# A change to a kernel

A Trainium2 kernel in Tile. Each change is traced through the code before it is run; then its result is given, and at the end why.

## The inputs

From the reference program:

~~~python
D_MODEL = 1024
BATCH = 1
SEQ = 1024
DEPTH = 1
DEC_BATCH = 8
DEC_SEQ = 1
PAST_LEN = 8192
PAGE_SIZE = 128
GLA_HEADS = 4
GLA_KEY = D_MODEL // 2
GLA_VAL = D_MODEL
GLA_DK = GLA_KEY // GLA_HEADS
GLA_DV = GLA_VAL // GLA_HEADS
GLA_LORA = 16
GLA_TAU = 16.0
GLA_CHUNK = 64
RWKV_HEAD = 64
RWKV_WIDTH = D_MODEL
RWKV_HEADS = RWKV_WIDTH // RWKV_HEAD
RWKV_DECAY_LORA = 64
RWKV_AAA_LORA = 64
RWKV_DECAY_SCALE = 0.606531
GLA_SPLITS = (GLA_KEY, GLA_KEY, GLA_VAL, GLA_VAL, GLA_LORA)
RWKV_SPLITS = (RWKV_WIDTH, RWKV_WIDTH, RWKV_WIDTH, RWKV_WIDTH,
               RWKV_DECAY_LORA, RWKV_AAA_LORA)
GLA_COLS = sum(GLA_SPLITS)
RWKV_COLS = sum(RWKV_SPLITS)
GATE_COLS = 2 * D_MODEL
N_IN = GLA_COLS + RWKV_COLS + GATE_COLS
DEEPNORM_ALPHA = (2.0 * DEPTH) ** 0.25
DEEPNORM_BETA = (8.0 * DEPTH) ** -0.25
LN_EPS = 1e-5
GLA_NORM_EPS = 1e-5
RWKV_GN_EPS = 64e-5
L2_EPS = 1e-12
kernel_name = "gla_rwkv7_gated_hybrid_step"
_drawn_inputs = setup_inputs
def setup_inputs(seed: int = 0) -> dict:
    key = jax.random.key(seed)
    ks = jax.random.split(key, 26)
    nrm = lambda k, shape, s: s * jax.random.normal(k, shape, jnp.float32)
    L = DEPTH
    return {
        "x_prompt": nrm(ks[0], (BATCH, SEQ, D_MODEL), 1.0),
        "x_sample": nrm(ks[1], (DEC_BATCH, DEC_SEQ, D_MODEL), 1.0),
        "state_gla": nrm(ks[2], (L, DEC_BATCH, GLA_HEADS, GLA_DK, GLA_DV), 0.5),
        "state_rwkv": nrm(ks[3], (L, DEC_BATCH, RWKV_HEADS, RWKV_HEAD, RWKV_HEAD), 0.3),
        "state_rwkv_shift": nrm(ks[4], (L, DEC_BATCH, RWKV_COLS), 1.0),
        "w_in": nrm(ks[5], (L, D_MODEL, N_IN), D_MODEL ** -0.5),
        "gla_alpha_w2": nrm(ks[6], (L, GLA_LORA, GLA_KEY), GLA_LORA ** -0.5),
        "gla_alpha_b": nrm(ks[7], (L, GLA_KEY), 0.5),
        "gla_norm_w": 1.0 + nrm(ks[8], (L, GLA_DV), 0.05),
        "rwkv_mu": jax.random.uniform(ks[9], (L, RWKV_COLS), jnp.float32),
        "rwkv_w0": nrm(ks[10], (L, RWKV_WIDTH), 0.5),
        "rwkv_w2": nrm(ks[11], (L, RWKV_DECAY_LORA, RWKV_WIDTH), RWKV_DECAY_LORA ** -0.5),
        "rwkv_a0": nrm(ks[12], (L, RWKV_WIDTH), 0.5),
        "rwkv_a2": nrm(ks[13], (L, RWKV_AAA_LORA, RWKV_WIDTH), RWKV_AAA_LORA ** -0.5),
        "rwkv_k_k": 0.85 + nrm(ks[14], (L, RWKV_WIDTH), 0.05),
        "rwkv_k_a": 1.0 + nrm(ks[15], (L, RWKV_WIDTH), 0.05),
        "rwkv_r_k": nrm(ks[16], (L, RWKV_HEADS, RWKV_HEAD), 0.1),
        "rwkv_lnx_w": 1.0 + nrm(ks[17], (L, RWKV_WIDTH), 0.05),
        "rwkv_lnx_b": nrm(ks[18], (L, RWKV_WIDTH), 0.02),
        "w_up_gla": nrm(ks[19], (L, GLA_VAL, D_MODEL), DEEPNORM_BETA * GLA_VAL ** -0.5),
        "w_up_rwkv": nrm(ks[20], (L, RWKV_WIDTH, D_MODEL), DEEPNORM_BETA * RWKV_WIDTH ** -0.5),
        "w_out": nrm(ks[21], (L, D_MODEL, D_MODEL), DEEPNORM_BETA * D_MODEL ** -0.5),
        "ln_g": 1.0 + nrm(ks[22], (L, D_MODEL), 0.05),
        "ln_b": nrm(ks[23], (L, D_MODEL), 0.02),
    }
def setup_inputs(seed=0):
    import zlib
    import numpy as np
    out = dict(_drawn_inputs(seed))
    spreads = {}
    factors = {'gla_norm_w': 8.0,
     'rwkv_k_k': 4.881,
     'rwkv_r_k': 3.201,
     'rwkv_lnx_w': 8.0,
     'rwkv_lnx_b': 8.0,
     'ln_b': 2.913}
    for name, (base, spread) in spreads.items():
        noise = np.random.default_rng([zlib.crc32(name.encode()), seed]).standard_normal(out[name].shape)
        drawn = base * np.exp(spread * noise) if base else spread * noise
        out[name] = __import__('jax').numpy.asarray(drawn.astype(out[name].dtype))
    for name, factor in factors.items():
        out[name] = (out[name] * factor).astype(out[name].dtype)
    return out
~~~

## The kernel

This version passes the check below. Parts that the changes do not touch are left out, as marked.

~~~python
import math
from contextlib import ExitStack
from types import SimpleNamespace
import numpy as np
import concourse.bass as bass
import concourse.tile as tile
from concourse import mybir
F32 = mybir.dt.float32
F32R = mybir.dt.float32r
I32 = mybir.dt.int32
U8 = mybir.dt.uint8
AF = mybir.ActivationFunctionType
ALU = mybir.AluOpType
AP = bass.AP
PSUM = bass.MemoryType.PSUM
DRAM = bass.MemoryType.DRAM
P = 128
D = 1024
NK = D // P
TP = 1024
NS = 8
T = TP + NS
HT = TP // 2
PASS = [(0, HT + NS, NS, [(0, 260), (260, 260)]), (HT + NS, HT, 0, [(0, 512)])]
GH, GDK, GDV = 4, 128, 256
RH, RN = 16, 64
NPAIR = RH // 2
C = 64
NCH = HT // C
GC = 128
NGC = HT // GC
# ... lines 32 to 34 left out
RCOLS = 4224
NRC = RCOLS // P
OFF_GA = OFF_R + RCOLS
OFF_GB = OFF_GA + D
HALF = HT + NS
# ... lines 40 to 46 stand in the diff
BANKS = {"proj": 2, "big": 2, "cbig": 1, "pch": 2, "pY": 1}
KEEP = 6
AHEAD = 2
HOP = 0.35
TABLE = 1.28
BIAS = 0.3
PRIO = {"evacuate": 1.0, "pair": 0.6, "x": 0.5, "lora": 0.5, "gate": 0.4, "head": 0.3, "w": 0.2, "out": -0.1,
        "state": -0.5}
# ... lines 55 to 60 stand in the diff
LN_EPS = 1e-5
ALPHA = 2.0 ** 0.25
KK_SCALE = 65536.0
CST = {}
_o = 0
# ... lines 66 to 75 left out
PV_W = _o
def constants():
# ... lines 78 to 83 left out
    same = (i[:, None] // RN) == (i[None, :] // RN)
    put("bones", same)
    put("center", np.eye(P) - same / RN)
    s, t = i[:, None] % C, i[None, :] % C
    put("gmask", np.where(i[None, :] < C, s < t, s <= t))
    lev = np.zeros((P, 64 * len(LEVELS)), np.float32)
    for n, m in enumerate(LEVELS):
        ri = np.array([x for x in range(P) if (x // m) % 2 == 1])
        j = i[:, None]
# ... lines 93 to 107 stand in the diff
        extra = len(ins) - 1
# ... lines 109 to 115 stand in the diff
    if name in ("tensor_scalar", "memset"):
        return 0.08 + n / 760
    return 0.1 + n / (300 if name == "tensor_copy" else 456)
class Engine:
    def __init__(self, **handles):
        self._handles = handles
    def __getattr__(self, name):
# ... lines 123 to 139 stand in the diff
    def __init__(self, gen, prio):
# ... lines 141 to 150 stand in the diff
        self.streams = []
        self.idle, self.make, self.home, self.wait = {}, {}, {}, {}
    def buffers(self, tag, bufs, make):
        self.idle[tag], self.make[tag], self.wait[tag] = [0.0] * bufs, make, 0
    def get(self, tag, n=1, keep=0):
        idle = self.idle[tag]
        if keep:
            yield lambda: len(idle) >= n + max(keep, self.wait[tag])
        elif len(idle) < n:
            self.wait[tag] += n
            yield lambda: len(idle) >= n
            self.wait[tag] -= n
        return [self.take(tag) for _ in range(n)] if n > 1 else self.take(tag)
# ... lines 164 to 171 left out
    def free(self, *xs):
        for x in xs:
            n = x.tensor.name
            self.idle[self.home.pop(n)].append(max(self.ready.pop(n)[0], self.read.pop(n, 0.0)))
# ... lines 176 to 187 left out
                return
            if isinstance(x, Op):
                s.op = x
            else:
                s.cond = x
# ... lines 193 to 199 stand in the diff
                    continue
                if by != eng:
                    at += HOP
                elif eng != "P" and x is not op.out:
                    at += 0.13
                t = max(t, at)
            t = max(t, self.read.get(op.out.tensor.name, 0.0))
            end = t + cost + (BIAS if eng == "V" and len(op.ways) > 1 else 0.0)
            if best is None or end < best[0]:
                best = end, t
                op.eng, op.fn, op.cost = eng, fn, cost
        return best[1]
    def run(self):
        while self.streams:
            best, before = None, list(self.streams)
            for s in before:
                self.advance(s)
                if s.op is not None:
                    t = self.start(s.op)
                    key = t - s.prio * (ON_PE if s.op.eng == "P" else 1.0)
                    if s.op.table not in (None, self.table):
                        key += TABLE
                    if best is None or key < best[0]:
                        best = key, t, s
            if best is None:
                assert self.streams != before, "streams wait for one another"
                continue
            _, t, s = best
# ... lines 228 to 234 stand in the diff
                self.nc.scalar.preload_act_table_set(self.table)
# ... lines 236 to 242 stand in the diff
                n = x.tensor.name
                self.read[n] = max(self.read.get(n, 0.0), end)
class Kern(Order):
    def __init__(self, tc, a, o):
        super().__init__(tc.nc)
        self.tc, self.nc, self.a, self.o = tc, tc.nc, a, o
        self.es = ExitStack()
    def pool(self, name, bufs=1, space=None, side=None):
        kw = {}
        if space is not None:
            kw["space"] = space
# ... lines 254 to 256 left out
    def row(self, n=HALF, keep=0):
        x = yield from self.get("row", 1, keep)
        return x[:, :n]
    def rows(self, count, n=HALF):
        xs = yield from self.get("row", count)
        return [x[:, :n] for x in xs]
    def wides(self, count):
        xs = yield from self.get("wide", count)
        return [x[:, :2 * HT] for x in xs]
    def bank(self, tag, shape):
        x = yield from self.get(tag)
        n = 1
        for d in shape[1:]:
            n *= d
        x = x[:shape[0], :n]
        if len(shape) == 3:
            x = x.rearrange("p (a b) -> p a b", b=shape[2])
        elif len(shape) == 4:
            x = x.rearrange("p (a b c) -> p a b c", b=shape[2], c=shape[3])
        return x
    def tr(self, out, x):
        p = x.shape[0]
# ... lines 279 to 282 left out
    def pvec(self, name, j):
        o, w = PV[name]
        return self.pv[:, o + j:o + j + 1]
    def setup(self):
        nc, a = self.nc, self.a
        E = mybir.EngineType
        self.es.enter_context(self.tc.manual_schedule(engines={E.PE, E.Activation, E.DVE, E.Pool, E.SP}))
        cp = self.pool("const")
        wp = self.pool("w", side="left")
        self.dr = self.pool("dr", space=DRAM)
# ... lines 293 to 297 left out
        for tag, (shape, bufs) in SBUF.items():
            self.buffers(tag, bufs, lambda tag=tag, shape=shape, bufs=bufs: r1.tile(shape, F32, name=tag, bufs=bufs))
        for tag, (shape, bufs) in WBUF.items():
            dt = F32 if tag == "wraw" else F32R
            self.buffers(tag, bufs, lambda tag=tag, shape=shape, bufs=bufs, dt=dt: wp.tile(shape, dt, name=tag, bufs=bufs))
# ... lines 303 to 307 left out
        self.cons = cp.tile([P, CST_W], F32, name="cons")
        nc.scalar.dma_start(self.cons, a["cst"])
        self.pv = cp.tile([P, PV_W], F32, name="pv")
        nc.scalar.dma_start(self.pv, a["pv"])
        self.ident = self.cst("ident")
        self.omu = cp.tile([P, NRC], F32, name="omu")
        o = PV["mu"][0]
        nc.vector.tensor_scalar(self.omu, self.pv[:, o:o + NRC], -1.0, 1.0, ALU.mult, ALU.add)
        self.oka = cp.tile([P, 8], F32, name="oka")
        o = PV["ka"][0]
        nc.vector.tensor_scalar(self.oka, self.pv[:, o:o + 8], -1.0, 1.0, ALU.mult, ALU.add)
        self.bias = {}
        for n, v in [("glaeps", GLA_EPS), ("gneps", GN_EPS), ("lneps", LN_EPS), ("one", 1.0),
                     ("kkl", 0.5 * math.log(KK_SCALE))]:
            t = cp.tile([P, 1], F32, name="b_" + n)
            nc.vector.memset(t, v)
            self.bias[n] = t
        dbg = getattr(self, "dbg", {})
        self.o_gla = dbg.get("o_gla", None) or self.dr.tile([D, T], F32, name="o_gla")
        self.o_rwkv = dbg.get("o_rwkv", None) or self.dr.tile([D, T], F32, name="o_rwkv")
# ... lines 328 to 330 left out
        self.lev = cp.tile([P, 64 * len(LEVELS)], F32, name="lev")
        nc.scalar.dma_start(self.lev, a["lev"])
        self.ones = cp.tile([P, P], F32, name="ones")
        nc.vector.memset(self.ones, 1.0)
        self.gw2 = cp.tile([16, GH * GDK], F32, name="w2")
        nc.scalar.dma_start(self.gw2, a["gla_alpha_w2"])
        self.GS = [cp.tile([P, GDV], F32, name=f"GS{h}") for h in range(GH)]
        self.smp = cp.tile([P, 4, NPAIR, NS], F32, name="smp")
        self.RS = self.dr.tile([4, NS, D], F32, name="RS")
        self.WA = self.dr.tile([2, NS, D], F32, name="WA")
        self.tail = cp.tile([P, NS + 1, NRC], F32, name="tail")
        self.carry = cp.tile([P, NRC], F32, name="carry")
        self.shT = cp.tile([P, NRC, NS], F32, name="shT")
        nc.scalar.dma_start(self.shT, a["shiftT"])
# ... lines 345 to 353 stand in the diff
            yield wait
        base, n = PASS[i][:2]
        raws, his, xs = [], [], []
        self.xq.append(xs)
        def high():
            for k in range(NK):
                yield lambda: len(raws) > k
                h = yield from self.get(f"xh{k}")
                yield self.A.copy(h[:, :n], raws[k])
                his.append(h[:, :n])
        def low():
            for k in range(NK):
                yield lambda: len(his) > k
                lo = yield from self.get(f"xl{k}")
                yield self.E.tensor_sub(lo[:, :n], raws[k], his[k].bitcast(F32))
                self.free(raws[k])
                xs.append((his[k], lo[:, :n]))
        self.spawn(high(), PRIO["x"])
        self.spawn(low(), PRIO["x"])
        for k in range(NK):
            raw = yield from self.row(n)
            rows = slice(k * P, (k + 1) * P)
            yield self.S.dma_start(raw, src[k] if isinstance(src, list) else src[rows, base:base + n])
            raws.append(raw)
    def load_w(self):
# ... lines 379 to 381 left out
        def high():
            for n in range(len(todo)):
                yield lambda: len(raws) > n
                hi = yield from self.get("whi")
                yield self.A.copy(hi, raws[n])
                his.append(hi)
        def low():
            for n in range(len(todo)):
                yield lambda: len(his) > n
                lo = yield from self.get("wlo")
                yield self.E.tensor_sub(lo, raws[n], his[n].bitcast(F32))
                self.free(raws[n])
                self.ws.append((his[n], lo))
        self.spawn(high(), PRIO["w"])
        self.spawn(low(), PRIO["w"])
        for src, c0, j in todo:
            raw = yield from self.get("wraw")
# ... lines 399 to 401 left out
    def blocks(self):
        xs = None
        for b in self.plan:
# ... lines 405 to 417 left out
            for tt, (t0, n) in enumerate(tiles):
# ... lines 419 to 421 left out
                for k in range(NK):
                    yield lambda: len(xs) > k
                    hi, lo = (x[:, k % 4 * P:k % 4 * P + P] for x in w[k // 4])
# ... lines 425 to 451 left out
    def gla_head(self, c, h, rows, g):
        a, n, A, V, E, S_ = self.a, c.n, self.A, self.V, self.E, self.S
# ... lines 454 to 466 left out
        yield A.activation(al, al, AF.Exp, scale=-1.0)
        yield A.activation(al, al, AF.Ln, bias=self.bias["one"])
# ... lines 469 to 476 left out
        yield A.activation(al, al, AF.Exp, scale=1.0 / 16.0)
# ... lines 478 to 507 left out
        S = self.GS[h] if c.i else None
        def vk(x):
            s = slice(x * P, (x + 1) * P)
            pt = yield from self.bank("big", [P, 3 * P])
# ... lines 512 to 519 left out
        for x in range(NGC):
            s = slice(x * P, (x + 1) * P)
            VKn = (yield from vk(x + 1)) if x < NGC - 1 else None
            pb = yield from self.bank("big", [P, 4, P])
            po, pS = pb[:, 0:2], pb[:, 2:4].rearrange("p a b -> p (a b)")
# ... lines 525 to 531 left out
            Sn = self.GS[h] if x == NGC - 1 else (yield from self.get("S"))
# ... lines 533 to 539 left out
            S, VK = Sn, VKn
# ... lines 541 to 554 left out
        yield A.activation(s1, s1, AF.Exp, scale=-0.5)
# ... lines 556 to 564 left out
    def gla_sample(self, h, q, k, v, al, bufs):
        a, A, V = self.a, self.A, self.V
# ... lines 567 to 569 left out
        vs = yield from self.get("vs")
# ... lines 571 to 575 left out
        W = 2
        def load(n):
# ... lines 578 to 623 left out
    def tails(self):
        for j in range(3):
            pt = yield from self.bank("big", [3 * NRC, P])
            yield self.tr(pt, self.tail[:, 3 * j:3 * j + 3].rearrange("p s c -> p (s c)"))
            st_ = yield from self.get("sto")
            st = st_[:3 * NRC]
# ... lines 630 to 636 left out
    def shift(self, c, j, dst, smp):
        i, A, V = c.i, self.A, self.V
        mu, omu = self.pvec("mu", j), self.omu[:, j:j + 1]
        last = len(c.tiles) - 1
# ... lines 641 to 665 left out
    def pair(self, c, p, st, gate):
        d = SimpleNamespace()
        yield lambda: len(self.idle["wide"]) > 4 and c.fronts == p and c.lw_ready
        yield from self.front(c, p, st, d)
        yield from self.back(d)
        yield lambda: self.chained == p - 1 + NPAIR * c.i
# ... lines 672 to 675 left out
    def front(self, c, p, st, d):
        a, A, V, E = self.a, self.A, self.V, self.E
        wides = yield from self.wides(5)
        AR, BK, *GG = (x.rearrange("p (c t) -> p c t", c=NCH) for x in wides[:4])
        L_ = wides[4]
        l2 = yield from self.get("l2s")
        yield self.S.dma_start(l2, a["lora2"][:, p * P:(p + 1) * P])
        r, kb, v = (x[:, :HT] for x in st)
        bones = self.cst("bones")
        def bc(ap):
            return ap.rearrange("p (c t) -> p c t", t=C)
        ta, tb, td, te, Pc_ = yield from self.rows(5)
        ta, tb, td, te = (x[:, :HT] for x in (ta, tb, td, te))
        Pc_ = Pc_[:, :NCH * (C + 1)]
        Pc = Pc_.rearrange("p (c t) -> p c t", t=C + 1)
        yield A.activation(te, kb, AF.Square, scale=self.pvec("kk", p))
        pw = yield from self.bank("big", [P, HT])
        yield self.P.matmul(pw, l2[0:64], c.lw[0:64, :HT], start=True, stop=True)
        yield A.activation(ta, pw, AF.Sigmoid, bias=self.pvec("w0", p))
        self.free(pw)
        pa = yield from self.bank("big", [P, HT])
        yield self.P.matmul(pa, l2[64:128], c.lw[64:128, :HT], start=True, stop=True)
        yield A.activation(td, pa, AF.Sigmoid, bias=self.pvec("a0", p))
        self.free(pa, l2)
        pn = yield from self.bank("big", [P, HT])
        yield self.P.matmul(pn, bones, te, start=True, stop=True)
        yield V.tensor_tensor_scan(tb, self.reset, ta, 0.0, ALU.mult, ALU.add)
# ... lines 703 to 705 left out
        yield A.activation(te, te, AF.Ln, scale=KK_SCALE)
        yield A.activation(te, te, AF.Exp, scale=-0.5, bias=self.bias["kkl"])
        yield A.activation(Pc[:, :, 1:], bc(tb), AF.Exp, scale=-LAM)
        yield A.activation(tb, tb, AF.Exp, scale=LAM)
        yield V.scalar_tensor_tensor(ta, kb, self.pvec("kk", p), te, ALU.mult, ALU.mult)
        yield E.tensor_scalar(te, td, self.pvec("ka", p), self.oka[:, p:p + 1], ALU.mult, ALU.add)
        yield V.scalar_tensor_tensor(AR[:, :, 0:C], bc(ta), -1.0, Pc[:, :, 0:C], ALU.mult, ALU.mult)
        yield E.tensor_mul(td, td, ta)
        yield E.tensor_mul(kb, kb, te)
# ... lines 715 to 732 stand in the diff
                yield V.tensor_mul(GG[h][:, cs], p1, mk)
                self.free(p1)
        NU = 4 * NCH
        LD = self.dr.tile([4, NCH, 32, 32], F32, name=f"LD{c.i}{p}")
# ... lines 737 to 743 stand in the diff
        self.free(pb, te)
# ... lines 745 to 750 stand in the diff
        yield self.S.dma_start(L_, LD.rearrange("n c s t -> (n c) (s t)").unsqueeze(0).to_broadcast([4, NU, 1024]))
        tm = yield from self.get("Xt")
        for j in range(31):
            w, ni = 31 - j, j // 4 + 1
            tv = tm[:, :ni * w].rearrange("p (s t) -> p s t", t=w)
# ... lines 756 to 761 stand in the diff
        for q in range(2):
# ... lines 763 to 869 stand in the diff
        pcn = yield from self.bank("cbig", [P, HT])
        yield self.P.matmul(pcn, self.cst("center"), y, start=True, stop=True)
        yield A.activation(sq, pcn, AF.Square)
        yield A.copy(y, pcn)
        self.free(pcn)
        pv = yield from self.bank("cbig", [P, HT])
        yield self.P.matmul(pv, self.cst("bones"), sq, start=True, stop=True)
        yield A.activation(sq, pv, AF.Ln, scale=1.0 / RN, bias=self.bias["gneps"])
        self.free(pv)
        yield A.activation(sq, sq, AF.Exp, scale=-0.5)
        yield E.tensor_mul(y, y, sq)
        yield A.activation(y, y, AF.Identity, scale=self.pvec("lnw", p), bias=self.pvec("lnb", p))
        yield E.tensor_add(y, y, d.bonus[:, :HT])
        yield lambda: len(gate) == 1
        yield E.tensor_mul(y, y, gate[0][:, :HT])
        yield self.S.dma_start(self.o_rwkv[p * P:(p + 1) * P, c.base:c.base + HT], y)
        self.free(y, sq, d.bonus, *gate)
    def rwkv_sample(self):
        a, A, V, E, S_ = self.a, self.A, self.V, self.E, self.S
        NL = len(LANE)
        for n in range(2):
            pt = yield from self.bank("cbig", [P, P])
            yield self.tr(pt, self.smp[:, 2 * n:2 * n + 2].rearrange("p q c b -> p (q c b)"))
            so = yield from self.get("sto")
            yield A.copy(so, pt)
            self.free(pt)
            for q in range(2):
                yield S_.dma_start(self.RS[2 * n + q].rearrange("b (c f) -> c b f", f=P), so[64 * q:64 * q + 64])
            self.free(so)
        lane_, X_, m_ = yield from self.rows(3)
        lane_, X_, m_ = lane_[:, :NL * RN], X_[:, :6 * RN], m_[:, :4 * RN]
        lane = lane_.rearrange("p (n k) -> p n k", n=NL)
        for b in range(NS):
            yield S_.dma_start(lane[b * RH:(b + 1) * RH].rearrange("p n k -> p (n k)"), a["lane"])
        w0, a0, kkv, kav, rkv, lnw, lnb = (lane[:, n] for n in range(NL))
        X = X_.rearrange("p (q k) -> p q k", q=6)
        yield S_.dma_start(X[:, 0:4], self.RS.rearrange("q b (h k) -> (b h) q k", h=RH))
        yield S_.dma_start(X[:, 4:6], self.WA.rearrange("q b (h k) -> (b h) q k", h=RH))
        r, kb, v, g, w, aa = (X[:, n] for n in range(6))
        tmp, kk, bon, y = (m_[:, n * RN:(n + 1) * RN] for n in range(4))
        st = yield from self.get("st")
# ... lines 911 to 915 left out
        yield A.activation(w, w, AF.Exp, scale=-LAM)
        yield V.tensor_mul(kk, kb, kkv)
        yield V.tensor_mul(tmp, kk, kk)
        yield V.tensor_reduce(st[:, 0:1], tmp, mybir.AxisListType.X, ALU.add)
# ... lines 920 to 934 left out
        W = 8
# ... lines 936 to 939 left out
        for n in range(RN // W):
            vs = slice(n * W, (n + 1) * W)
# ... lines 942 to 973 left out
        pt = yield from self.bank("big", [P, NK * NS])
# ... lines 975 to 1021 left out
    def load_out(self):
# ... lines 1023 to 1029 left out
        for k in range(NK):
# ... lines 1031 to 1037 left out
            for hf in range(2):
                raw = yield from self.row(512)
                yield self.S.dma_start(raw, self.a["w_out"][k * P:(k + 1) * P, 512 * hf:512 * hf + 512])
                hi, lo = (x[hf].bitcast(F32R) for x in parts)
# ... lines 1042 to 1045 left out
    def out(self, c, xs):
        rows = [(n * P, P, c.i * HT + n * P) for n in range(HT // P)]
        if c.ns:
            rows.append((HT, NS, TP))
        for t0, w, x0 in rows:
# ... lines 1051 to 1055 left out
            st = yield from self.get("st")
            for j in range(2):
                ps = yield from self.get("proj")
                q = ps[:w]
                for k in range(NK):
                    yield lambda: len(xs) > k and len(self.wo) > k
                    hi, lo = (x[j] for x in self.wo[k])
# ... lines 1063 to 1070 left out
        A, V, E = self.A, self.V, self.E
# ... lines 1072 to 1079 left out
        yield A.activation(rs, rs, AF.Exp, scale=-0.5)
# ... lines 1081 to 1090 left out
    def add(self, c, act, src=None, c0=0, post=None):
# ... lines 1092 to 1099 left out
    def make_plan(self):
        w_in = self.a["w_in"]
        for c in self.ctx:
# ... lines 1103 to 1114 left out
            for p in range(NPAIR):
                rows, done = [], SimpleNamespace(g=[])
                for n in range(3):
                    self.add(c, lambda c=c, rows=rows, n=n, p=p: self.rwkv_row(c, rows, n, p), w_in,
                             OFF_R + (8 * n + p) * P,
                             (lambda c=c, p=p, rows=rows, g=c.rg[p]: self.spawn(self.pair(c, p, rows, g), PRIO["pair"])) if n == 2 else None)
                if p == 0:
                    self.add(c, lambda c=c: self.gla_lora(c), w_in, OFF_A)
# ... lines 1123 to 1125 left out
                if p % 2 == 0:
                    rows = []
                    offs = [(OFF_Q + h * GDK, GDK ** -0.5), (OFF_K + h * GDK, 1.0)]
                    offs += [(OFF_V + h * GDV + j * P, 1.0) for j in range(2)]
                    for n, (off, scale) in enumerate(offs):
                        self.add(c, lambda c=c, rows=rows, scale=scale: self.gla_row(c, rows, scale), w_in, off,
                                 (lambda c=c, h=h, rows=rows, g=c.gg[h]: self.spawn(self.gla_head(c, h, rows, g), PRIO["head"])) if n == 3 else None)
                else:
                    for j in range(2):
                        silu(OFF_G + h * GDV + j * P, c.gg[h])
                if p == NPAIR - 1:
                    silu(OFF_R + (24 + p) * P, c.rg[p], (3, p))
                merge(2)
        for c in self.ctx:
            self.swap(self.o_gla, c.i, lambda c=c: c.gla_done == GH)
            for x in range(NK):
                self.add(c, lambda c=c, x=x: self.up_row(c, 0, x), self.a["w_up_gla"], x * P)
            self.swapped()
        for c in self.ctx:
            self.swap(self.o_rwkv, c.i, lambda c=c: c.rwkv_done == NPAIR and self.sampled)
            for x in range(NK):
                self.add(c, lambda c=c, x=x: self.up_row(c, 1, x), self.a["w_up_rwkv"], x * P)
            self.swapped()
        for c in self.ctx:
            self.swap(self.mg[c.i], c.i, lambda c=c: c.merged == NK)
            self.add(c, lambda xs, c=c: self.out(c, xs))
            self.swapped()
    def run_all(self):
# ... lines 1154 to 1156 left out
        self.setup()
        self.ctx = [SimpleNamespace(i=i, base=b, n=n, ns=ns, tiles=t, gla_done=0, rwkv_done=0, fronts=0, lw_ready=False, merged=0, gated=0,
                                    rg=[[] for _ in range(NPAIR)], gg=[[] for _ in range(GH)])
                    for i, (b, n, ns, t) in enumerate(PASS)]
        self.make_plan()
# ... lines 1162 to 1168 stand in the diff
        self.spawn(samples(), PRIO["state"])
        self.spawn(self.load_out(), PRIO["out"])
        self.run()
        self.es.close()
LANE = ["rwkv_w0", "rwkv_a0", "rwkv_k_k", "rwkv_k_a", "rwkv_r_k", "rwkv_lnx_w", "rwkv_lnx_b"]
def layout(i):
# ... lines 1175 to 1177 left out
    pv = np.concatenate([ch(i["rwkv_mu"][0]), ch(i["rwkv_w0"][0]), ch(i["rwkv_a0"][0]), ch(i["rwkv_k_k"][0]),
# ... lines 1179 to 1182 left out
    xT = f(np.concatenate([xp[:HT], xs, xp[HT:]], axis=0).T)
    return {
        "cst": cst, "lev": lev, "pv": f(pv), "xT": xT, "x": f(x), "w_in": f(i["w_in"][0]),
        "gla_alpha_w2": f(i["gla_alpha_w2"][0]), "state_gla": f(i["state_gla"]), "state_rwkv": f(i["state_rwkv"]),
        "shiftT": f(i["state_rwkv_shift"][0].reshape(NS, NRC, P).transpose(2, 1, 0)),
# ... lines 1188 to 1192 left out
OUTS = [("y_p", (1, TP, D)), ("y_s", (NS, 1, D)), ("gla_p", (1, 1, GH, GDK, GDV)), ("rwkv_p", (1, 1, RH, RN, RN)),
        ("shift_p", (1, 1, RCOLS)), ("gla_s", (1, NS, GH, GDK, GDV)), ("rwkv_s", (1, NS, RH, RN, RN)),
        ("shift_s", (1, NS, RCOLS))]
def kernel(**inputs):
# ... lines 1197 to 1200 left out
    ins = {k: nc.dram_tensor(k, v.shape, mybir.dt.from_np(v.dtype), kind="ExternalInput").ap() for k, v in arrays.items()}
    outs = {n: nc.dram_tensor(n, s, F32, kind="ExternalOutput").ap() for n, s in OUTS}
    with tile.TileContext(nc) as tc:
        Kern(tc, ins, outs).run_all()
    res = run_bass_kernel_spmd(nc, [arrays], core_ids=[0]).results[0]
    return tuple(res[n] for n, _ in OUTS)
~~~

## The check

Each version is built for the chip and then run in the instruction-level simulator with its race detector on. The run must end, and the outputs must be finite and agree with the reference within bounds. A version can fail by a data race, a semaphore race, a deadlock, NaN or inf, wrong values, a read of memory that it has not written, or a refusal by the build. The simulator fills memory that was never written with NaN and refuses most reads of bytes that still belong to an earlier tile. Tile gives a tile its slot at its first write; tiles of one tag take their slots in the order in which the code first writes them, while other ready work may be reordered; a deadlock over slots is found when the kernel is built.

## Change 1, to the kernel above

~~~diff
--- before.py
+++ after.py
@@ -40,7 +40,7 @@
 SBUF = {
     "row": ([P, HALF], 34), "wide": ([P, 2 * HALF], 10), "alr": ([16, HALF], 2), "lw": ([P, HALF], 2),
     "l2s": ([P, P], 2), "pc": ([P, NCH], 3), "X": ([P, 256], 1),
-    "Xt": ([P, P], 1), "S": ([P, GDV], 2), "vs": ([NS, GDV], 1), "s0p": ([P, P], 2), "rh": ([C, P], 2),
+    "Xt": ([P, P], 1), "S": ([P, GDV], 2), "vs": ([NS, GDV], 1), "s0p": ([P, C], 2), "rh": ([P, C], 2),
     "sto": ([P, P], 1), "bnd": ([P, 1], 3), "st": ([P, 16], 3),
 }
 WBUF = {"whi": ([P, 512], 4), "wlo": ([P, 512], 4), "wraw": ([P, 512], 3)}
@@ -55,6 +55,7 @@
 ON_PE = 0.2
 SIGMOID, EXP = "sigmoid_and_others", "natural_log_exp_and_others"
 SETS = {AF.Sigmoid: SIGMOID, AF.Tanh: SIGMOID, AF.Exp: EXP, AF.Ln: EXP}
+HS = (slice(0, 64), slice(64, 128))
 LEVELS = [1, 2, 4, 8, 16, 32, 64]
 GLA_EPS = 1e-5
 GN_EPS = 64e-5
@@ -93,15 +94,19 @@
         lev[:, 64 * n:64 * n + 64] = ((j // (2 * m)) == (ri[None, :] // (2 * m))) & ((j // m) % 2 == 0)
     return c, lev
 class Op:
-    def __init__(self, ways, out, ins, lag=0.0, table=None, load=0.0):
-        self.ways, self.out, self.ins, self.lag, self.table, self.load = ways, out, ins, lag, table, load
+    def __init__(self, ways, out, ins, lag=0.0, table=None, load=(0.0, 0.0, ())):
+        self.ways, self.out, self.ins, self.lag, self.table = ways, out, ins, lag, table
+        self.load, self.second, self.cols = load
         self.eng, self.fn, self.cost = ways[0]
 def price(eng, name, out, args, ins):
     n = out.free_size()
     src = [x for x in ins if x.tensor.space != PSUM] if eng == "A" else ins
     if eng == "P":
-        passes = 1 if name == "matmul" and args[0].dtype == F32R else 4
-        return n * passes / 2400 + 0.003
+        if name == "transpose":
+            return n / 1200 + 0.003
+        if args[0].dtype == F32R:
+            return n / 2400 + 0.003
+        return max(n, args[0].free_size()) / 1200 + n / 1200 + 0.003
     if eng == "S":
         return 0.48
     if eng == "A":
@@ -109,7 +114,7 @@
         return 0.052 + n / 1200 + (0.042 if len(src) == len(ins) else 0.0) + 0.094 * extra
     wide = max([n, *(x.free_size() for x in ins)]) if name in ("tensor_reduce", "bn_stats", "bn_aggr") else n
     if eng == "V":
-        if name in ("tensor_copy", "memset") and ins and ins[0].tensor.space != PSUM:
+        if name in ("tensor_copy", "copy", "memset") and ins and ins[0].tensor.space != PSUM:
             wide = wide / 2
         scalars = sum(x.free_size() == 1 for x in ins[1:]) if name in ("scalar_tensor_tensor", "tensor_scalar") else 0
         return 0.068 + wide / 960 + 0.06 * scalars
@@ -123,17 +128,20 @@
         def make(out, *args, **kw):
             ins = [x for x in (*args, *kw.values()) if isinstance(x, AP)]
             ways = []
-            lag, table, load = 0.0, None, 0.0
+            lag, table, load = 0.0, None, (0.0, 0.0, ())
             for eng, handle in self._handles.items():
-                call = getattr(handle, name)
+                call = getattr(handle, "tensor_copy" if (eng, name) == ("V", "copy") else name)
                 ways.append((eng, lambda call=call: call(out, *args, **kw), price(eng, name, out, args, ins)))
             if eng == "S":
                 lag = 1.7 + out.nbytes() / 3.6e5
             elif eng == "A" and name == "activation":
                 table = SETS.get(args[1])
             elif eng == "P":
-                f32r = name == "matmul" and args[0].dtype == F32R
-                load = (args[0].free_size() if name == "matmul" else args[0].shape[0]) * (1 if f32r else 2) / 1200
+                n = args[0].free_size() if name == "matmul" else args[0].shape[0]
+                p0 = out.base_partition() // 32
+                once = name == "transpose" or args[0].dtype == F32R
+                load = (n / 1200, 0.0 if once else max(out.free_size(), n) / 1200,
+                        tuple(range(p0, p0 + (out.shape[0] + 31) // 32)))
             return Op(ways, out, ins, lag, table, load)
         return make
 class Stream:
@@ -141,10 +149,10 @@
         self.gen, self.prio, self.op, self.cond = gen, prio, None, None
 class Order:
     def __init__(self, nc):
-        self.P, self.A, self.V, self.G, self.S, self.E = (Engine(**e) for e in (
+        self.P, self.A, self.V, self.G, self.S, self.E, self.C = (Engine(**e) for e in (
             {"P": nc.tensor}, {"A": nc.scalar}, {"V": nc.vector}, {"G": nc.gpsimd}, {"S": nc.sync},
-            {"V": nc.vector, "G": nc.gpsimd}))
-        self.last = 0.0
+            {"V": nc.vector, "G": nc.gpsimd}, {"A": nc.scalar, "V": nc.vector}))
+        self.last, self.second, self.cols = 0.0, 0.0, [0.0] * 4
         self.time = dict.fromkeys("PAVGS", 0.0)
         self.table = EXP
         self.ready, self.read = {}, {}
@@ -193,7 +201,7 @@
     def start(self, op):
         best = None
         for eng, fn, cost in op.ways:
-            t = self.time[eng]
+            t = self.last if eng == "P" else self.time[eng]
             for x in (op.out, *op.ins):
                 at, by = self.ready.get(x.tensor.name, (0.0, None))
                 if eng == "S" and by == "D" and x is op.out:
@@ -228,7 +236,10 @@
             op, s.op = s.op, None
             cost = op.cost
             if op.eng == "P":
-                t = max(t, self.last + op.load)
+                if any(self.cols[n] >= self.time["P"] for n in op.cols):
+                    t = max(t, self.time["P"], self.last + self.second + op.load)
+                else:
+                    t = max(t, self.last + 0.056)
             if op.table not in (None, self.table):
                 cost += TABLE
                 self.table = op.table
@@ -236,7 +247,9 @@
             op.fn()
             self.time[op.eng] = t + cost
             if op.eng == "P":
-                self.last = t
+                self.last, self.second = t, op.second
+                for n in op.cols:
+                    self.cols[n] = t + cost
             end = max(t + cost + op.lag, self.ready.get(op.out.tensor.name, (0.0,))[0])
             self.ready[op.out.tensor.name] = end, "D" if op.eng == "S" else op.eng
             for x in op.ins:
@@ -345,9 +358,8 @@
         self.reset = cp.tile([P, HT], U8, name="reset")
         nc.vector.memset(self.reset, 1)
         nc.vector.memset(self.reset[:, ::C], 0)
-        self.Sx = [cp.tile([P, P], F32, name=f"Sx{n}") for n in range(2)]
-        self.Sp = [cp.tile([P, P], F32, name=f"Sp{n}") for n in range(NPAIR)]
-        for t in self.Sx + self.Sp:
+        self.Sp = [cp.tile([P, C], F32, name=f"Sp{n}") for n in range(NPAIR)]
+        for t in self.Sp:
             nc.gpsimd.memset(t, 0.0)
     def load_x(self, src, i, wait=None):
         if wait is not None:
@@ -715,18 +727,18 @@
         yield E.tensor_mul(AR[:, :, C:], bc(r), Pc[:, :, 1:])
         pc = yield from self.get("pc")
         yield E.tensor_copy(pc, Pc[:, :, C])
-        yield E.tensor_mul(BK[:, :, 0:C], bc(td), bc(tb))
-        yield E.tensor_mul(BK[:, :, C:], bc(kb), bc(tb))
+        for h, hs in enumerate(HS):
+            yield E.tensor_mul(BK[hs, :, h * C:h * C + C], bc(td)[hs], bc(tb)[hs])
+            yield E.tensor_mul(BK[hs, :, C - h * C:2 * C - h * C], bc(kb)[hs], bc(tb)[hs])
         yield V.scalar_tensor_tensor(te, r, self.pvec("rk", p), kb, ALU.mult, ALU.mult)
-        self.free(ta, tb, td, Pc_, r)
+        self.free(ta, tb, td, r)
         c.fronts += 1
         if c.fronts == NPAIR:
             self.free(c.lw)
         mk = self.cst("gmask").unsqueeze(1).to_broadcast([P, 4, P])
         for c4 in range(NCH // 4):
             cs = slice(4 * c4, 4 * c4 + 4)
-            for h in range(2):
-                hs = slice(64 * h, 64 * h + 64)
+            for h, hs in enumerate(HS):
                 p1 = yield from self.bank("big", [P, 4, P])
                 for x in range(4):
                     yield self.P.matmul(p1[:, x], BK[hs, 4 * c4 + x], AR[hs, 4 * c4 + x], start=True, stop=True)
@@ -737,7 +749,7 @@
         for q in range(2):
             b = slice(32 * q, 32 * q + 32)
             for h in range(2):
-                yield self.S.dma_start(LD[2 * q + h].rearrange("c s t -> s c t"), GG[h][b, :, b])
+                yield self.S.dma_start(LD[2 * q + h].rearrange("c s t -> s c t"), GG[h][HS[h]][b, :, b])
         pb = yield from self.bank("big", [P, HT])
         yield self.P.matmul(pb, bones, te, start=True, stop=True)
         yield V.tensor_mul(kb, pb, v)
@@ -745,6 +757,7 @@
         L = L_.rearrange("p (s t) -> p s t", t=32)
         X_ = yield from self.get("X")
         X = X_.rearrange("p (i t) -> p i t", t=32)
+        yield E.memset(Pc_, 0.0)
         yield E.memset(X, 0.0)
         for q in range(4):
             yield E.memset(X_[NU * q:NU * q + NU, q::36], 1.0)
@@ -756,6 +769,7 @@
             yield V.tensor_mul(tv, X[:, 0:ni, j:j + 1].to_broadcast([P, ni, w]), L[:, j:j + 1, j + 1:].to_broadcast([P, ni, w]))
             yield V.tensor_add(X[:, 0:ni, j + 1:], X[:, 0:ni, j + 1:], tv)
         self.free(L_, tm)
+        XT = Pc_[:, :HT].rearrange("p (c t) -> p c t", c=NCH)
         XD = self.dr.tile([4 * NCH, 32, 32], F32, name=f"XD{c.i}{p}")
         yield self.S.dma_start(XD.rearrange("u (i g) t -> g u i t", g=4), X)
         self.free(X_)
@@ -763,107 +777,109 @@
             b = slice(32 * q, 32 * q + 32)
             for h in range(2):
                 n = 2 * q + h
-                yield self.S.dma_start(GG[h][b, :, b], XD[n * NCH:(n + 1) * NCH].rearrange("c s t -> s c t"))
-        d.AR, d.BK, d.G, d.v, d.bonus, d.pc = AR, BK, GG, st[2], st[1], pc
+                yield self.S.dma_start(XT[HS[h]][b, :, b], XD[n * NCH:(n + 1) * NCH].rearrange("c s t -> s c t"))
+        d.AR, d.BK, d.G, d.XT, d.v, d.bonus, d.pc = AR, BK, GG, XT, st[2], st[1], pc
     def back(self, d):
-        GG = d.G
-        X1_, As_ = yield from self.rows(2, 2 * NCH * 32)
-        X1 = X1_.rearrange("p (h c t) -> p h c t", h=2, c=NCH)[0:32]
+        GG, XT = d.G, d.XT
+        X1_, As_ = yield from self.rows(2, NCH * 32)
+        X1, As = (x.rearrange("p (c t) -> p c t", t=32) for x in (X1_, As_))
+        q = [slice(32 * n, 32 * n + 32) for n in range(4)]
+        one, two = (q[0], HS[1]), (q[1], HS[1])
+        yield self.E.memset(X1[q[3]], 0.0)
+        yield self.E.memset(As[q[2]], 0.0)
         for h in range(2):
-            yield self.V.transpose(X1[:, h], GG[h][0:32, :, 0:32])
-        pA_ = yield from self.bank("cbig", [P, 2, NCH, 32])
-        pA = pA_[32:64]
+            yield self.V.transpose(X1[q[2 * h]], XT[q[2 * h], :, 0:32])
+        pA = yield from self.bank("cbig", [P, NCH, 32])
+        for x in range(NCH):
+            for h in range(2):
+                yield self.P.matmul(pA[q[h + 1], x], GG[h][one[h], x, 32:64], X1[one[h], x], start=True, stop=True)
         for h in range(2):
-            for x in range(NCH):
-                yield self.P.matmul(pA[:, h, x], GG[h][0:32, x, 32:64], X1[:, h, x], start=True, stop=True)
-        self.free(X1_)
-        As = As_.rearrange("p (h c t) -> p h c t", h=2, c=NCH)[32:64]
-        yield self.A.copy(As, pA)
-        self.free(pA_)
-        pZ = yield from self.bank("cbig", [32, 2, NCH, 32])
-        for h in range(2):
-            for x in range(NCH):
-                yield self.P.matmul(pZ[:, h, x], As[:, h, x], GG[h][32:64, x, 32:64], start=True, stop=True)
-        self.free(As_)
-        for h in range(2):
-            yield self.A.copy(GG[h][0:32, :, 32:64], pZ[:, h])
-        self.free(pZ)
+            yield self.C.copy(As[q[2 * h + 1]], pA[q[h + 1]])
+        self.free(pA, X1_)
+        pZ = yield from self.bank("cbig", [P, NCH, 32])
+        for x in range(NCH):
+            for h in range(2):
+                yield self.P.matmul(pZ[q[2 * h], x], As[two[h], x], XT[two[h], x, 32:64], start=True, stop=True)
+        for h, hs in enumerate(HS):
+            yield self.C.copy(XT[q[2 * h], :, 32:64], pZ[q[2 * h]])
+            yield self.C.copy(GG[h][hs, :, 0:C], d.AR[hs, :, 0:C])
+        self.free(pZ, As_)
     def chain(self, c, p, d):
         A, V = self.A, self.V
-        AR, BK, GG, pc = d.AR, d.BK, d.G, d.pc
-        lo, hi = slice(0, 64), slice(64, 128)
+        AR, BK, GG, XT, pc = d.AR, d.BK, d.G, d.XT, d.pc
         UV, BT = {}, {}
+        HV = HS[::-1]
         def group(gi):
             u, bt = ubt[gi], ubt[2 + gi]
-            u4 = u.rearrange("p (c t) -> p c t", c=4)
+            u4 = u.rearrange("p (c h v) -> p c h v", c=4, h=2)
             pv = yield from self.bank("cbig", [P, 2, P])
             for x in range(2):
                 tok = slice((4 * gi + 2 * x) * C, (4 * gi + 2 * x + 2) * C)
                 yield self.tr(pv[:, x], d.v[:, tok])
             for e in range(2):
-                yield A.copy(u4[hi, e::2], pv[64 * e:64 * e + 64])
+                for h in range(2):
+                    yield self.C.copy(u4[HV[h], e::2, h], pv[HS[e], :, 64 * h:64 * h + 64])
             self.free(pv)
             pb = yield from self.bank("cbig", [P, 4, P])
             for x in range(4):
                 yield self.tr(pb[:, x], BK[:, 4 * gi + x])
-            yield A.copy(bt, pb.rearrange("p c t -> p (c t)"))
+            yield self.C.copy(bt, pb.rearrange("p c t -> p (c t)"))
             self.free(pb)
-            UV[gi], BT[gi] = u, bt
+            UV[gi], BT[gi] = u4, bt.rearrange("p (c t) -> p c t", c=4)
         S = self.Sp[p]
-        s0p = yield from self.get("s0p")
-        yield A.activation(s0p, S, AF.Copy, scale=pc[:, 0:1])
         ubt = yield from self.rows(4, 4 * P)
         yield from group(0)
+        for h, hs in enumerate(HS):
+            yield self.C.copy(UV[0][hs, 0, h], S[hs])
         yield from group(1)
         self.free(BK, d.v)
         pY = yield from self.bank("pY", [P, NCH, C])
         for x in range(NCH):
-            gi, cc = x // 4, x % 4
-            u, bt = UV[gi][:, P * cc:P * cc + P], BT[gi][:, P * cc:P * cc + P]
-            pr = yield from self.bank("pch", [C, P])
-            for h in range(2):
-                hb = slice(64 * h, 64 * h + 64)
-                yield self.P.matmul(pr[:, hb], GG[h][hi, x, 0:C], u[hi, hb], start=(h == 0), stop=False, skip_group_check=True)
-            yield self.P.matmul(pr, AR[:, x, 0:C], S, start=False, stop=True, skip_group_check=True)
+            u, bt = UV[x // 4][:, x % 4], BT[x // 4][:, x % 4]
+            pr = yield from self.bank("pch", [P, C])
+            for h, hs in enumerate(HS):
+                yield self.P.matmul(pr[hs], GG[h][:, x, 0:C], u[:, h], start=True, stop=True)
             rh = yield from self.get("rh")
             yield V.tensor_copy(rh, pr)
             self.free(pr)
-            yield self.P.matmul(pY[:, x], S, AR[:, x, C:], start=True, stop=False)
-            pu = yield from self.bank("pch", [C, P])
-            for h in range(2):
-                hb = slice(64 * h, 64 * h + 64)
-                yield self.P.matmul(pu[:, hb], GG[h][lo, x, 0:C], rh[:, hb], start=True, stop=True)
+            for h, hs in enumerate(HS):
+                yield self.P.matmul(pY[hs, x], u[hs, h], AR[hs, x, C:], start=True, stop=False)
+            s0p = yield from self.get("s0p")
+            for h, hs in enumerate(HS):
+                yield A.activation(s0p[hs], u[hs, h], AF.Copy, scale=pc[hs, x:x + 1])
+            pu = yield from self.bank("pch", [P, C])
+            for h, hs in enumerate(HS):
+                yield self.P.matmul(pu[hs], XT[hs, x], rh[hs], start=True, stop=True)
             self.free(rh)
-            yield A.copy(u[lo], pu)
+            for h, hs in enumerate(HS):
+                yield self.C.copy(u[hs, h], pu[hs])
             self.free(pu)
             pS = yield from self.bank("pch", [P, C])
-            Sn = self.Sp[p] if x == NCH - 1 else self.Sx[x % 2]
-            for h, b in enumerate((lo, hi)):
-                yield self.P.matmul(pS[b], bt[:, 64 * h:64 * h + 64], u[:, 64 * h:64 * h + 64], start=True, stop=True)
-            for h, b in enumerate((lo, hi)):
-                yield V.scalar_tensor_tensor(Sn[b, b], pS[b], pc[b, x:x + 1], s0p[b, b], ALU.mult, ALU.add)
+            for h, hs in enumerate(HS):
+                yield self.P.matmul(pS[hs], bt[:, hs], u[:, h], start=True, stop=True)
+            if x + 1 < NCH:
+                un = UV[(x + 1) // 4][:, (x + 1) % 4]
+                for h, hs in enumerate(HS):
+                    yield V.scalar_tensor_tensor(un[hs, h], pS[hs], pc[hs, x:x + 1], s0p[hs], ALU.mult, ALU.add)
+            else:
+                yield V.scalar_tensor_tensor(S, pS, pc[:, x:x + 1], s0p, ALU.mult, ALU.add)
             self.free(pS, s0p)
-            S = Sn
-            if x + 1 < NCH:
-                s0p = yield from self.get("s0p")
-                yield A.activation(s0p, S, AF.Copy, scale=pc[:, x + 1:x + 2])
-            for h, b in enumerate((lo, hi)):
-                yield self.P.matmul(pY[b, x], u[:, 64 * h:64 * h + 64], GG[h][:, x, C:], start=False, stop=True)
-        self.free(AR, *GG, pc, *ubt[2:])
+            for h, hs in enumerate(HS):
+                yield self.P.matmul(pY[hs, x], u[:, h], GG[h][:, x, C:], start=False, stop=True)
+        self.free(AR, *GG, XT, pc, *ubt[2:])
         d.y, d.sq = ubt[:2]
         yield A.copy(d.y, pY.rearrange("p c t -> p (c t)"))
         self.free(pY)
         if c.i:
             self.spawn(self.state(p, S), PRIO["state"])
     def state(self, p, S):
-        pt = yield from self.bank("cbig", [P, P])
+        pt = yield from self.bank("cbig", [C, P])
         yield self.tr(pt, S)
         so = yield from self.get("sto")
-        yield self.A.copy(so, pt)
+        yield self.A.copy(so[:C], pt)
         self.free(pt)
-        for h in range(2):
-            b = slice(64 * h, 64 * h + 64)
-            yield self.S.dma_start(self.o["rwkv_p"][0, 0, 2 * p + h], so[b, b])
+        yield self.S.dma_start(self.o["rwkv_p"][0, 0, 2 * p:2 * p + 2].rearrange("h v k -> v h k"),
+                               so[:C].rearrange("v (h k) -> v h k", h=2))
         self.free(so)
     def norm(self, c, p, d, gate):
         A, E, y, sq = self.A, self.E, d.y, d.sq
@@ -1162,7 +1178,7 @@
         def samples():
             yield lambda: self.ctx[1].fronts > 1 and self.ctx[0].gated == NPAIR + 2 * GH
             yield from self.rwkv_sample()
-            yield lambda: self.ctx[1].fronts == NPAIR
+            yield lambda: self.ctx[1].fronts == NPAIR and self.ctx[1].gated == NPAIR + 2 * GH
             yield from self.tails()
         self.spawn(self.blocks(), 0.0)
         self.spawn(self.load_w(), PRIO["w"])
~~~

### Trace

1. Hunks in order.
- `SBUF`: `s0p` and `rh` become [128, 64].
- `HS`, `Op`, `price`, `make`, `start`, `run`: cost model, so issue order changes; new engine choice `self.C` (ScalarE `copy` or VectorE `tensor_copy`).
- `setup`: `Sx` removed, `Sp` becomes [128, 64].
- `front`: `BK` is [B|K] for head 0, [K|B] for head 1; `Pc_` is kept, zeroed and reused as `XT`; `LD` reads `GG[h][HS[h]]`.
- `back`: `X1`, `As`, `pA`, `pZ` laid out by quadrant; `AR` copied into `GG`.
- `chain`: the state lives in `u[hs, h]`; banks `pch`, `pY` written per head.
- `state`: [64, 128] transpose, one DMA.
- `samples`: a longer wait before `tails`.

2. `BK`. For h=0, `td*tb` goes to columns 0:64 and `kb*tb` to 64:128. For h=1, `h*C:h*C+C` is 64:128 and `C-h*C:2*C-h*C` is 0:64. All 128 columns are written on both halves. `GG[0]` rows are B then K, `GG[1]` rows K then B. `gmask` uses `i % C` for the row, so the swap leaves it valid. `GG[h][HS[h]]` is the B rows in both heads, which is what `LD` needs.

3. `XT`. `Pc` is last read by `E.tensor_copy(pc, Pc[:, :, C])`; `E.memset(Pc_, 0.0)` follows and covers 520 columns, `XT` uses 512. The DMAs fill rows 0:32 and 64:96 at columns 0:32, rows 32:64 and 96:128 at columns 32:64. The lower-left blocks keep the zero, as the masked `GG` gave before. `self.free(AR, *GG, XT, ...)` frees by `x.tensor.name`, the same tile as `Pc_`, once.

4. `back`, values. `X1[q[0]]` and `X1[q[2]]` come from `V.transpose`, `X1[q[3]]` is zeroed; `q[1]` is never read, since `one` is 0:32 and 64:128. Head 1: `GG[1][64:128, x, 32:64]` times `X1[64:128]`; rows 96:128 meet zeros, so the sum runs over s in 0:32. Output `pA[q[1]]` for head 0, `pA[q[2]]` for head 1. The copies go `pA[32:64]` to `As[32:64]` and `pA[64:96]` to `As[96:128]`. `As[q[2]]` is zero, so `As[64:128]` against `XT[64:128, x, 32:64]` picks rows 96:128, the second diagonal block; rows 64:96 there are still the memset's zeros. Results land in `pZ[0:32]`, `pZ[64:96]` and go to `XT[q[2h], :, 32:64]`. Operand starts are 0, 32, 64, lhsT and rhs equal in each.

5. Do the two heads collide in `pA`? Issue order is now x outer, h inner. Head 0 uses PE rows 0:32 into partitions 32:64; head 1 uses rows 64:128 into partitions 64:96, same bank. These are different row tiles. The Trainium skill, "PSUM — Partial Sum Buffer", quotes the vendor that different row tiles cannot access one bank at the same time and that software must synchronise them; its measurement of the error is for one bank × quadrant. Here the quadrants differ (1 and 2). Between two TensorE instructions Tile supplies queue order only, which does not keep row tiles apart. The earlier version had both heads on rows 0:32. Suspicion stays open: by bank a conflict, by quadrant none. `pZ` is alike: rows 32:64 into quadrant 0, rows 64:128 into quadrant 2.

6. `chain`, values. `u4[HV[h], e::2, h]` puts V of head 0 on partitions 64:128 and V of head 1 on 0:64, matching the K rows of `GG[h]`. The other half `u[hs, h]` takes S: chunk 0 from `self.C.copy(UV[0][hs, 0, h], S[hs])`, chunk x+1 from `un[hs, h]`. At x=3, `un` is `UV[1][:, 0]`, written by `group(1)` on the V half only. `pr[hs]` contracts 128 rows: A·S from the rows that `back` replaced with `AR`, plus the K·V part. `s0p` and the first `pY` matmul read S before `self.C.copy(u[hs, h], pu[hs])` overwrites it, in program order on tracked tiles. `bt[:, hs]` is head h's channels with rows in `BK` order, agreeing with `u[:, h]`. At x=7 all 128 partitions of `pS` and `s0p` are written, and `S` gets them. No unwritten read.

7. Accumulation in `pY`. At x=0: `pY[0:64, 0]` start, `pY[64:128, 0]` start, later both `start=False`. The start clears bits for the bank over the quadrants written only: 0–1 for head 0, 2–3 for head 1, so neither clears the other. Chunk 1 starts after chunk 0's closing matmuls in TensorE order; data of earlier columns stays. Sums are right.

8. Row tiles in `chain`. `matmul(pY[hs, x], u[hs, h], AR[hs, x, C:])` runs back to back for h=0 (PE rows 0:64, partitions 0:64) and h=1 (rows 64:128, partitions 64:128) into the one `pY` bank. `matmul(pu[hs], XT[hs, x], rh[hs])` does the same into one `pch` bank. The Trainium skill, "TensorE: Matmul & The Clock Gate", states that matmuls on different row groups run concurrently, starting a few ns apart, though ending in order. No semaphore stands between them. Before the change `pu` used rows `lo` for both heads and `pY` began with one 128-row matmul; `p1` takes a separate bank per head. One case existed: `pr` took rows 64:128 and then a 128-row matmul, whose rows overlap, so it is no precedent for disjoint tiles. The pairs here are new, unconditional, and occur on all 8 chunks; only the differing quadrants speak for them. `pr` and `pS` use all 128 rows, column tiles only, which the vendor allows.

9. Two engines on one bank. `self.C.copy(u[hs, h], pu[hs])` may go to ScalarE for one head and VectorE for the other; Tile serialises same-bank pairs of two engines within a tensor, which closes it. `un` takes one PSUM tensor input, `pS`, with `pc` and `s0p` starting on the same partition.

10. Slots. Each pair now holds one more `row` from `front` to `chain`, out of 34. `get` hands out only idle buffers, and a stall would trip `"streams wait for one another"`. The full demand depends on lines left out, so the total cannot be formed. `s0p` is taken and freed within a trip; `pch` holds one bank at a time.

11. `state`. `pt` is [64, 128]: rows v, columns (h, k); `so[:C]` is written before the DMA, whose view `v h k` matches both sides. `samples` waits on `ctx[1].gated`, whose increments are left out.

12. Weighing. Values, initialisation and accumulation bits trace correctly. What remains is steps 5 and 8: disjoint row tiles writing one bank with queue order alone, first in `pA` of pass 0, pair 0, the two often issued back to back, which the cost model now encourages. Against it stands that each pair writes separate quadrants. A stall over rows at build is possible but unshown and ranks lower. The forecast is a PSUM bank conflict, with a pass as the strong alternative.

Verdict before the run: it fails with a data race (chance of passing: 45 in 100).

### Result

The version passed the check.

## Why change 1 passed

A near version failed with a data race:

~~~text
PsumBankConflict: PSUM bank conflict (core 0): PE WRITE(pch_1481) and the earlier PE WRITE(pch_1481) both use PSUM bank 6, partitions 0-31, and nothing orders them: the earlier instruction is PE instruction #723 and engine PE is only synchronized with PE instructions through #705. PSUM collision: two Tensor Engine matmuls from different row tiles (stationary operands at SBUF partitions 64 and 0, tiling mode 64x64) write the same PSUM bank quadrant (partitions 0-63 and 0-63) without ordering. The PE array runs different row tiles of one tiling mode concurrently; on trn2 this is NRT error 1004 (PSUM_COLLISION) at 4 or more fp32 columns per matmul and silently wrong sums at 1-2 columns.
[cut]
~~~

From that version to this one (the hunks that bear on the fault; 8 others are left out):

~~~diff
--- before.py
+++ after.py
@@ -774,4 +770,5 @@
             yield V.tensor_add(X[:, 0:ni, j + 1:], X[:, 0:ni, j + 1:], tv)
         self.free(L_, tm)
+        XT = Pc_[:, :HT].rearrange("p (c t) -> p c t", c=NCH)
         XD = self.dr.tile([4 * NCH, 32, 32], F32, name=f"XD{c.i}{p}")
         yield self.S.dma_start(XD.rearrange("u (i g) t -> g u i t", g=4), X)
@@ -781,33 +778,34 @@
             for h in range(2):
                 n = 2 * q + h
-                yield self.S.dma_start(GG[h][HS[h]][b, :, b], XD[n * NCH:(n + 1) * NCH].rearrange("c s t -> s c t"))
-        d.AR, d.BK, d.G, d.v, d.bonus, d.pc = AR, BK, GG, st[2], st[1], pc
+                yield self.S.dma_start(XT[HS[h]][b, :, b], XD[n * NCH:(n + 1) * NCH].rearrange("c s t -> s c t"))
+        d.AR, d.BK, d.G, d.XT, d.v, d.bonus, d.pc = AR, BK, GG, XT, st[2], st[1], pc
     def back(self, d):
-        GG = d.G
+        GG, XT = d.G, d.XT
         X1_, As_ = yield from self.rows(2, NCH * 32)
         X1, As = (x.rearrange("p (c t) -> p c t", t=32) for x in (X1_, As_))
         q = [slice(32 * n, 32 * n + 32) for n in range(4)]
+        one, two = (q[0], HS[1]), (q[1], HS[1])
         yield self.E.memset(X1[q[3]], 0.0)
         yield self.E.memset(As[q[2]], 0.0)
         for h in range(2):
-            yield self.V.transpose(X1[q[2 * h]], GG[h][q[2 * h], :, 0:32])
+            yield self.V.transpose(X1[q[2 * h]], XT[q[2 * h], :, 0:32])
         pA = yield from self.bank("cbig", [P, NCH, 32])
-        one, two = (q[0], HS[1]), (q[1], HS[1])
         for x in range(NCH):
             for h in range(2):
                 yield self.P.matmul(pA[q[h + 1], x], GG[h][one[h], x, 32:64], X1[one[h], x], start=True, stop=True)
         for h in range(2):
-            yield self.copy(As[q[2 * h + 1]], pA[q[h + 1]])
+            yield self.C.copy(As[q[2 * h + 1]], pA[q[h + 1]])
         self.free(pA, X1_)
         pZ = yield from self.bank("cbig", [P, NCH, 32])
         for x in range(NCH):
             for h in range(2):
-                yield self.P.matmul(pZ[q[2 * h], x], As[two[h], x], GG[h][two[h], x, 32:64], start=True, stop=True)
-        for h in range(2):
-            yield self.copy(GG[h][q[2 * h], :, 32:64], pZ[q[2 * h]])
+                yield self.P.matmul(pZ[q[2 * h], x], As[two[h], x], XT[two[h], x, 32:64], start=True, stop=True)
+        for h, hs in enumerate(HS):
+            yield self.C.copy(XT[q[2 * h], :, 32:64], pZ[q[2 * h]])
+            yield self.C.copy(GG[h][hs, :, 0:C], d.AR[hs, :, 0:C])
         self.free(pZ, As_)
     def chain(self, c, p, d):
         A, V = self.A, self.V
-        AR, BK, GG, pc = d.AR, d.BK, d.G, d.pc
+        AR, BK, GG, XT, pc = d.AR, d.BK, d.G, d.XT, d.pc
         UV, BT = {}, {}
         HV = HS[::-1]
@@ -821,17 +819,17 @@
             for e in range(2):
                 for h in range(2):
-                    yield self.copy(u4[HV[h], e::2, h], pv[HS[e], :, 64 * h:64 * h + 64])
+                    yield self.C.copy(u4[HV[h], e::2, h], pv[HS[e], :, 64 * h:64 * h + 64])
             self.free(pv)
             pb = yield from self.bank("cbig", [P, 4, P])
             for x in range(4):
                 yield self.tr(pb[:, x], BK[:, 4 * gi + x])
-            yield self.copy(bt, pb.rearrange("p c t -> p (c t)"))
+            yield self.C.copy(bt, pb.rearrange("p c t -> p (c t)"))
             self.free(pb)
             UV[gi], BT[gi] = u4, bt.rearrange("p (c t) -> p c t", c=4)
         S = self.Sp[p]
-        s0p = yield from self.get("s0p")
-        yield A.activation(s0p, S, AF.Copy, scale=pc[:, 0:1])
         ubt = yield from self.rows(4, 4 * P)
         yield from group(0)
+        for h, hs in enumerate(HS):
+            yield self.C.copy(UV[0][hs, 0, h], S[hs])
         yield from group(1)
         self.free(BK, d.v)
@@ -841,32 +839,33 @@
             pr = yield from self.bank("pch", [P, C])
             for h, hs in enumerate(HS):
-                yield self.P.matmul(pr[hs], GG[h][HV[h], x, 0:C], u[HV[h], h], start=True, stop=False)
-            for h, hs in enumerate(HS):
-                yield self.P.matmul(pr[hs], AR[hs, x, 0:C], S[hs], start=False, stop=True)
+                yield self.P.matmul(pr[hs], GG[h][:, x, 0:C], u[:, h], start=True, stop=True)
             rh = yield from self.get("rh")
             yield V.tensor_copy(rh, pr)
             self.free(pr)
             for h, hs in enumerate(HS):
-                yield self.P.matmul(pY[hs, x], S[hs], AR[hs, x, C:], start=True, stop=False)
+                yield self.P.matmul(pY[hs, x], u[hs, h], AR[hs, x, C:], start=True, stop=False)
+            s0p = yield from self.get("s0p")
+            for h, hs in enumerate(HS):
+                yield A.activation(s0p[hs], u[hs, h], AF.Copy, scale=pc[hs, x:x + 1])
             pu = yield from self.bank("pch", [P, C])
             for h, hs in enumerate(HS):
-                yield self.P.matmul(pu[hs], GG[h][hs, x, 0:C], rh[hs], start=True, stop=True)
+                yield self.P.matmul(pu[hs], XT[hs, x], rh[hs], start=True, stop=True)
             self.free(rh)
             for h, hs in enumerate(HS):
-                yield self.copy(u[hs, h], pu[hs])
+                yield self.C.copy(u[hs, h], pu[hs])
             self.free(pu)
             pS = yield from self.bank("pch", [P, C])
-            Sn = self.Sp[p] if x == NCH - 1 else self.Sx[x % 2]
             for h, hs in enumerate(HS):
                 yield self.P.matmul(pS[hs], bt[:, hs], u[:, h], start=True, stop=True)
-            yield V.scalar_tensor_tensor(Sn, pS, pc[:, x:x + 1], s0p, ALU.mult, ALU.add)
+            if x + 1 < NCH:
+                un = UV[(x + 1) // 4][:, (x + 1) % 4]
+                for h, hs in enumerate(HS):
+                    yield V.scalar_tensor_tensor(un[hs, h], pS[hs], pc[hs, x:x + 1], s0p[hs], ALU.mult, ALU.add)
+            else:
+                yield V.scalar_tensor_tensor(S, pS, pc[:, x:x + 1], s0p, ALU.mult, ALU.add)
             self.free(pS, s0p)
-            S = Sn
-            if x + 1 < NCH:
-                s0p = yield from self.get("s0p")
-                yield A.activation(s0p, S, AF.Copy, scale=pc[:, x + 1:x + 2])
             for h, hs in enumerate(HS):
                 yield self.P.matmul(pY[hs, x], u[:, h], GG[h][:, x, C:], start=False, stop=True)
-        self.free(AR, *GG, pc, *ubt[2:])
+        self.free(AR, *GG, XT, pc, *ubt[2:])
         d.y, d.sq = ubt[:2]
         yield A.copy(d.y, pY.rearrange("p c t -> p (c t)"))
~~~

The weak place is `pr` in `chain`, where two contributions to one head must be summed in one `pch` bank. The near version summed them with two matmuls per head: `matmul(pr[hs], GG[h][HV[h], x, 0:C], u[HV[h], h], start=True, stop=False)`, then `matmul(pr[hs], AR[hs, x, 0:C], S[hs], start=False, stop=True)`. For h=0 the stationary operands start at partitions 64 and 0 and both write partitions 0:64, which fits the message: "stationary operands at SBUF partitions 64 and 0", "partitions 0-63 and 0-63", tag `pch`. The tile is not named `pr` there, but `pu` and `pS` have one matmul per half.

This version issues one 128-row matmul per head, `matmul(pr[hs], GG[h][:, x, 0:C], u[:, h], start=True, stop=True)`. For that, `back` copies `AR` into `GG[h][hs, :, 0:C]`, the inverse moves to `XT`, and the state sits in `u[hs, h]`.

The deciding rule, from the message: different row tiles of one tiling mode must not write the same bank quadrant unordered. The Trainium skill, "PSUM — Partial Sum Buffer", measures the error for that case. The remaining row-tile pairs write disjoint quadrants: `pA` 1 and 2, `pZ` 0 and 2, `pu` and the opening `pY` matmuls 0–1 and 2–3. The vendor sentence quoted in that page forbids the whole bank, wider than the message; these pairs on a chip are not run.

The trace in hindsight. Step 5 set the alternatives out, "by bank a conflict, by quadrant none", and left them open. Step 8 added "only the differing quadrants speak for them", and step 12 settled on "The forecast is a PSUM bank conflict". The assumption was that the vendor's whole-bank wording is the unit of conflict. The page that step 5 cited measures the two-row-tile error for one bank × quadrant and gives its guarding rule by bank × quadrant, so the quadrant count was the deciding test. The printed slices supplied it: `pA[q[h + 1], x]`, `pZ[q[2 * h], x]`, `pu[hs]` and `pY[hs, x]` share no quadrant between the two heads. The other writes into `pY[hs, x]` use all 128 rows and follow the opening ones through `pu` and the copy into `u[hs, h]`. Step 12's "which the cost model now encourages" was asserted without tracing `run`. The value traces of steps 2 to 4, 6 and 7 recount correctly.

To carry over. When a change puts two heads on different partition halves of TensorE operands, list for each PSUM bank the row tile and the output quadrants of every unordered matmul pair: the check reports a conflict where different row tiles of one tiling mode write the same quadrant, as in an accumulation split over both halves. Disjoint quadrants passed the check here, while the vendor's wording is by bank, so the chip remains to be run.
